# A change to a kernel

A Trainium2 kernel in Tile. Each change is traced through the code before it is run; then its result is given, and at the end why.

## The inputs

From the reference program:

~~~python
D_MODEL = 1024
BATCH = 1
SEQ = 256
DEPTH = 2
N_META = 16
LRU_WIDTH = 512
LRU_HEADS = 8
LRU_HEAD_DIM = LRU_WIDTH // LRU_HEADS
CONV_WIDTH = 4
LRU_C = 8.0
MLA_HEADS = 8
Q_LORA = 384
KV_LORA = 256
QK_NOPE = 64
QK_ROPE = 32
QK_DIM = QK_NOPE + QK_ROPE
V_DIM = 64
MLA_WIDTH = MLA_HEADS * V_DIM
ROPE_THETA = 10000.0
ATTN_BLOCK = 128
D_MIX = LRU_WIDTH + MLA_WIDTH
SPLIT_1 = LRU_WIDTH
SPLIT_2 = 2 * LRU_WIDTH
SPLIT_3 = 2 * LRU_WIDTH + Q_LORA
SPLIT_4 = 2 * LRU_WIDTH + Q_LORA + KV_LORA
D_IN = 2 * LRU_WIDTH + Q_LORA + KV_LORA + QK_ROPE
PEER_HEADS = 8
N_KEYS = 128
N_EXPERTS = N_KEYS * N_KEYS
PEER_TOPK = 16
D_QUERY = 256
D_SUBKEY = D_QUERY // 2
PEER_CHUNK = 128
EPS = 1e-6
NEG_INF = -1e30
kernel_name = "hymba_rglru_mla_peer_trunk"
~~~

The reference program's inputs, by name, type and shape:

~~~text
x: float32 [1, 256, 1024]
meta_tokens: float32 [16, 1024]
mix_norm_g: float32 [2, 1024]
w_in: float32 [2, 1024, 1696]
conv_w: float32 [2, 4, 512]
conv_b: float32 [2, 512]
lru_wa: float32 [2, 8, 64, 64]
lru_ba: float32 [2, 8, 64]
lru_wx: float32 [2, 8, 64, 64]
lru_bx: float32 [2, 8, 64]
lru_lambda: float32 [2, 512]
q_lora_norm_g: float32 [2, 384]
w_uq: float32 [2, 384, 768]
kv_lora_norm_g: float32 [2, 256]
w_ukv: float32 [2, 256, 1024]
q_head_norm_g: float32 [2, 96]
k_head_norm_g: float32 [2, 96]
lru_out_norm_g: float32 [2, 512]
attn_out_norm_g: float32 [2, 512]
w_out: float32 [2, 1024, 1024]
ffn_norm_g: float32 [2, 1024]
peer_wq: float32 [2, 1024, 2048]
peer_subkeys: float32 [2, 2, 128, 128]
peer_u: float32 [2, 16384, 1024]
peer_v: float32 [2, 16384, 1024]
~~~

## The kernel

This version passes the check below. Parts that the changes do not touch are left out, as marked.

~~~python
from contextlib import ExitStack
import itertools
import numpy as np
import concourse.bass as bass
import concourse.tile as tile
from concourse import mybir
F32 = mybir.dt.float32
F32R = mybir.dt.float32r
F16 = mybir.dt.float16
BF16 = mybir.dt.bfloat16
I32 = mybir.dt.int32
U32 = mybir.dt.uint32
AF = mybir.ActivationFunctionType
ALU = mybir.AluOpType
AX = mybir.AxisListType
PSUM = bass.MemoryType.PSUM
L = 2
D = 1024
S = 256
NM = 16
T = NM + S
TN = 128
H = 8
NK = 128
EPS = 1e-6
NEG = -1e30
ST = ((16, 128), (144, 128), (0, 128))
QT = ((16, 144), (144, 272))
C_MIX, C_FFN, C_CW, C_CB, C_BA, C_BX, C_LAM = 0, 8, 16, 32, 36, 40, 44
C_QL, C_KVL, C_LO, C_AO, C_QN, C_QR, C_KN, C_KR = 48, 51, 53, 57, 61, 62, 63, 64
NCOL = 65
K_ID, K_ONE, K_HS = 0, 128, 129
NCST = 146
M_COS, M_SIN, M_TRI, M_VM, M_SEL = 0, 272, 544, 672, 1184
NSEL = 10
NMST = M_SEL + 8 * NSEL
N_IN, N_OUT, N_WQ = 14, 8, 16
GSCALE = 1024.0
HQ = (1, 3, 0, 2)
WS = 1024.0
NSP = (48, 48)
NU = (2, 2)
UB = (((56, 126, 28),), ((54, 127, 20),))
PF = 7
XV = 6
WHOLE = {"uT": ((1, 5, 9, 13, 17), (1, 3, 6, 10, 14)), "v": ((15, 24, 33, 42, 51, 60), ())}
NHL = 3
ATT = ((3, 7), (1, 7))
LRU_AT = (1, 2, 3, 4)
LRU_FIRST = 0
PUMP = (1.5, 1.15, (1.0, 0.92))
PRI = 40
VEND = 127.0
NWARM = 48
NC2 = 112
def whole(w, l, b):
    return w in WHOLE and b // 2 in WHOLE[w][l]
def constants():
    c = np.zeros((128, NCST), np.float32)
    m = np.zeros((128, NMST), np.float32)
    s = np.zeros((32, 6, 128), np.float32)
    p = np.arange(128)
    c[:, K_ID:K_ID + 128] = np.eye(128, dtype=np.float32)
    c[:, K_ONE] = 1.0
    c[p, K_HS + p % 16] = 1.0
    freq = np.float32(10000.0) ** (-np.arange(16, dtype=np.float32) / np.float32(16))
    ang = (np.arange(T, dtype=np.float32)[None, :] * freq[p % 16][:, None]).astype(np.float32)
    sign = np.where(p % 32 < 16, -1.0, 1.0)[:, None]
    m[:, M_COS:M_COS + T] = np.cos(ang.astype(np.float64))
    m[:, M_SIN:M_SIN + T] = np.sin(ang.astype(np.float64)) * sign
    m[:, M_TRI:M_TRI + 128] = np.where(p[None, :] > p[:, None], NEG, 0.0)
    for h in range(H):
        m[16 * h:16 * h + 16, M_VM + 64 * h:M_VM + 64 * h + 64] = 1.0
    for b in range(4):
        m[p, M_SEL + NSEL * b + 1 + 2 * b + p // 64] = 1.0
        s[2 * b + p // 64, b, p] = 1.0
    for b in range(2):
        m[p, M_SEL + NSEL * (4 + b) + 1 + 4 * b + np.array(HQ)[p // 32]] = 1.0
        s[8 + 4 * b + np.array(HQ)[p // 32], 4 + b, p] = 1.0
    s[16:32] = s[0:16]
    m[:32, M_SEL + NSEL * 6 + 9] = 1.0
    m[:, M_SEL + NSEL * 7] = 1.0
    return c, m, s
def prep(i):
    i = {k: np.asarray(v) for k, v in i.items()}
    o = {}
    x = np.concatenate([i["meta_tokens"], i["x"][0]], axis=0)
    o["xT"] = x.T.reshape(8, 128, T).transpose(1, 0, 2)
    def blocks(w):
        l, k, n = w.shape
        return w.reshape(l, k // 128, 128, n // 128, 128).transpose(0, 3, 2, 1, 4).reshape(l, n // 128, 128, k)
    w = i["w_in"]
    o["w_in"] = blocks(np.concatenate(
        [w[:, :, 1408:1664]] + [w[:, :, 1664:1696]] * 4 + [w[:, :, 0:1024], w[:, :, 1024:1408]], axis=2))
    wo = i["w_out"].reshape(L, 2, 4, 128, 4, 2, 128).transpose(0, 1, 4, 3, 5, 2, 6)
    o["w_out"] = wo.reshape(L, 8, 128, D)
    o["wq"] = blocks(i["peer_wq"])
    u = i["peer_u"].reshape(L, 128, 128, 8, 128)
    o["uT"] = u.transpose(0, 2, 4, 3, 1).reshape(L, 128, 128, D)
    o["v"] = i["peer_v"].reshape(L, 128, 128, D).transpose(0, 2, 1, 3)
    o["ur"] = u.reshape(L, 128, 128, D).transpose(0, 2, 1, 3)
    def cols(v):
        return v.reshape(L, -1, 128).transpose(0, 2, 1)
    o["cols"] = np.concatenate([
        cols(i["mix_norm_g"]), cols(i["ffn_norm_g"]),
        i["conv_w"].reshape(L, 16, 128).transpose(0, 2, 1), cols(i["conv_b"]),
        cols(i["lru_ba"].reshape(L, 512)), cols(i["lru_bx"].reshape(L, 512)), cols(i["lru_lambda"]),
        cols(i["q_lora_norm_g"]), cols(i["kv_lora_norm_g"]), cols(i["lru_out_norm_g"]), cols(i["attn_out_norm_g"]),
        np.concatenate([i["q_head_norm_g"][:, :64]] * 2, axis=1)[:, :, None],
        np.concatenate([i["q_head_norm_g"][:, 64:]] * 4, axis=1)[:, :, None],
        np.concatenate([i["k_head_norm_g"][:, :64]] * 2, axis=1)[:, :, None],
        np.concatenate([i["k_head_norm_g"][:, 64:]] * 4, axis=1)[:, :, None],
    ], axis=2)
    def diag(w):
        d = np.zeros((L, 128, 4, 128), np.float32)
        for h in range(8):
            r = 64 * (h % 2)
            d[:, r:r + 64, h // 2, r:r + 64] = w[:, h]
        return d
    o["wa"] = diag(i["lru_wa"])
    o["wx"] = diag(i["lru_wx"])
    q = i["w_uq"].reshape(L, 3, 128, H, 96)
    o["uq"] = np.concatenate([q[..., :64].reshape(L, 3, 128, 512), q[..., HQ + tuple(4 + k for k in HQ), 64:].reshape(L, 3, 128, 256)], axis=3).transpose(0, 2, 1, 3)
    kv = i["w_ukv"].reshape(L, 2, 128, H, 128)
    o["ukv"] = np.concatenate([kv[..., :64].reshape(L, 2, 128, 512), kv[..., 64:].reshape(L, 2, 128, 512)], axis=3).transpose(0, 2, 1, 3)
    o["sk"] = i["peer_subkeys"].transpose(0, 3, 1, 2)
    o["cst"], o["mst"], o["sel"] = constants()
    return {k: np.ascontiguousarray(v) for k, v in o.items()}
def trunk(tc, a, out, dbg=None):
    nc = tc.nc
    V, A, P, G = nc.vector, nc.scalar, nc.tensor, nc.gpsimd
    def dma(o, i):
        nc.sync.dma_start(out=o, in_=i)
    def bc(ap, axis, n):
        ap = ap.unsqueeze(axis)
        s = list(ap.shape)
        s[axis] = n
        return ap.to_broadcast(s)
    def flat(ap):
        return ap.rearrange("p a b -> p (a b)")
    with ExitStack() as ctx:
        per = ctx.enter_context(tc.tile_pool(name="per", bufs=1))
        raw_p = ctx.enter_context(tc.tile_pool(name="raw", bufs=1))
        hl_p = ctx.enter_context(tc.tile_pool(name="hl", bufs=NHL))
        psp = ctx.enter_context(tc.tile_pool(name="psp", bufs=2, space=PSUM))
        PB = {"u": 2, "g": 2, "v": 4}
        def ps(tag):
            return psp.tile([128, 512], F32, name="ps_" + tag, tag=tag, bufs=PB[tag])
        def gathers(l):
            ng = (NM if l == 0 else 0) // 16 + NSP[l] // 16
            r = [(g, w) for g in range(ng) for w in range(2)]
            r = [(g, 0) for g in range(NU[l])] + [x for x in r if x[1] or x[0] >= NU[l]]
            return [(g, w, s) for g, w in r for s in range(16)]
        order = []
        for l in range(L):
            order += [("w_in", l, b) for b in range(N_IN)]
            order += [("w_out", l, b) for b in range(N_OUT)]
            order += [("wq", l, b) for b in range(N_WQ)]
            gs = gathers(l)
            for b in range(NK):
                order.append(("uT", l, b))
                want = sum(n * min(max(b - lo, 0) / (hi - lo), 1.0) for lo, hi, n in UB[l])
                while len(gathers(l)) - len(gs) < want:
                    order.append(("gather", l, gs.pop(0)))
            nv = len(gs)
            for b in range(NK):
                order.append(("v", l, b))
                while gs and nv - len(gs) < (b + 1) * nv / VEND:
                    order.append(("gather", l, gs.pop(0)))
        st = {"dma": 0, "conv": 0, "k": 0}
        raws, hls, hook = {}, {}, {}
        base = [raw_p.tile([128, D], F32, name="raw%d" % i) for i in range(PF)]
        free = [(i - PF, None, t) for i, t in enumerate(base)]
        heavy = ("uT", "v", "gather")
        def issue(n):
            while st["dma"] < min(n, len(order)):
                w, l, b = order[st["dma"]]
                ok = [f for f in free if f[1] is None or w in heavy and f[1] == l]
                if not ok:
                    return
                f = min(ok, key=lambda f: f[0])
                free.remove(f)
                t = f[2]
                if w == "gather":
                    hook["load"](t, *b)
                else:
                    dma(t, a[w][l, b])
                raws[st["dma"]] = f
                st["dma"] += 1
        def conv(n):
            while st["conv"] < min(n, len(order)):
                k = st["conv"]
                issue(len(order))
                f = raws.pop(k)
                r = f[2]
                st["conv"] += 1
                if whole(*order[k]):
                    hls[k] = (k,) + f[1:]
                    continue
                free.append((k,) + f[1:])
                if order[k][0] == "gather":
                    hook["step"](r, *order[k][2])
                    continue
                hi = hl_p.tile([128, D], F16, name="hi", tag="hi")
                lo = hl_p.tile([128, D], F16, name="lo", tag="lo")
                with tc.high_priority(offset=PRI):
                    A.activation(hi, r, AF.Copy, scale=WS)
                    V.scalar_tensor_tensor(out=lo, in0=r, scalar=WS, in1=hi, op0=ALU.mult, op1=ALU.subtract)
                hls[k] = (hi, lo)
        def ahead(k, n):
            while n:
                k += 1
                if k < len(order) and order[k][0] != "gather":
                    n -= 1
                elif k >= len(order):
                    break
            return k
        def block(kind, l, b):
            k = st["k"]
            while order[k][0] == "gather":
                k += 1
            assert order[k] == (kind, l, b), (order[k], kind, l, b)
            st["k"] = k + 1
            conv(ahead(k, NHL - 1) + 1)
            return hls.pop(k)
        def mm3(o, w, xhi, xlo, first=True, n=8, off=0):
            hi, lo = w
            for c in range(n):
                s = slice((off + c) * 128, (off + c) * 128 + 128)
                P.matmul(o, hi[:, s], xhi[:, c], start=first and c == 0, stop=False, skip_group_check=True)
                P.matmul(o, hi[:, s], xlo[:, c], start=False, stop=False, skip_group_check=True)
            for c in range(n):
                s = slice((off + c) * 128, (off + c) * 128 + 128)
                P.matmul(o, lo[:, s], xhi[:, c], start=False, stop=c == n - 1, skip_group_check=True)
        cst = per.tile([128, NCST], F32, name="cst")
        hT = per.tile([128, 8, T], F32, name="hT")
        idb = per.tile([128, 128], BF16, name="idb")
        nwt = per.tile([128, 2, 24], F32, name="nwt")
        iok = per.tile([128, 16, 16], F16, name="iok")
        iota = per.tile([128, 64, 2], F16, name="iota")
        ident = cst[:, K_ID:K_ID + 128]
        one = cst[:, K_ONE:K_ONE + 1]
        cols = [per.tile([128, NCOL], F32, name="col%d" % l) for l in range(L)]
        def area(tag, dt, shape=None, name=None):
            return per.tile(shape or [128, 8, T], dt, name=name or tag, tag=tag)
        def pow_rstd(o, i):
            p, n = i.shape
            xh, t = nwt[:p, 0, :n], nwt[:p, 1, :n]
            V.tensor_scalar(out=xh, in0=i, scalar1=-0.5, scalar2=None, op0=ALU.mult)
            V.tensor_scalar(out=o.bitcast(I32), in0=i.bitcast(I32), scalar1=-0.5, scalar2=1597463007.0, op0=ALU.mult, op1=ALU.add)
            for _ in range(3):
                if n == 1:
                    V.scalar_tensor_tensor(out=t, in0=o, scalar=xh, in1=o, op0=ALU.mult, op1=ALU.mult)
                else:
                    V.tensor_tensor(out=t, in0=o, in1=o, op=ALU.mult)
                    V.tensor_tensor(out=t, in0=t, in1=xh, op=ALU.mult)
                V.scalar_tensor_tensor(out=o, in0=t, scalar=1.5, in1=o, op0=ALU.add, op1=ALU.mult)
        def sums(pool, tag, items, m, bank="g", c0=0):
            sp = ps(bank)
            for i, (lt, x) in enumerate(items):
                P.matmul(sp[:m, c0:T], lt, x, start=i == 0, stop=i == len(items) - 1)
            r = pool.tile([m, T], F32, name="r" + tag, tag="rsum", bufs=2)
            A.activation(r[:, c0:], sp[:m, c0:T], AF.Copy)
            return r
        def columns(r, m, sl=ST, bank="g"):
            cp = ps(bank)
            for k, (t0, w) in enumerate(sl):
                P.transpose(cp[:, 16 * k:16 * k + m], r[:m, t0:t0 + w], ident[:m, :m])
            return cp.rearrange("p (a b) -> p a b", b=16)
        def fold(x, n):
            while n > 1:
                n //= 2
                V.tensor_tensor(out=x[:, 0:n], in0=x[:, 0:n], in1=x[:, n:2 * n], op=ALU.add)
            return [(one, x[:, 0])]
        def finish_rstd(r, width, pool, tag, bank="g", c0=0):
            nt = 2 if c0 else 3
            cp = columns(r, 1, ST[:nt], bank=bank)
            ms = pool.tile([128, 3], F32, name="ms", tag="ms" + tag)
            rs = pool.tile([128, 3], F32, name="rs", tag="rs" + tag)
            V.tensor_scalar(out=ms[:, :nt], in0=cp[:, 0:nt, 0], scalar1=1.0 / width, scalar2=EPS, op0=ALU.mult, op1=ALU.add)
            pow_rstd(rs[:, :nt], ms[:, :nt])
            return rs
        def rows(rs, o, c0=0):
            for k in (0, 1) if c0 else (2, 0, 1):
                t0, w = ST[k]
                P.transpose(o[:, t0:t0 + w], rs[:, k:k + 1].to_broadcast([128, 128]), ident)
        def hsplit(c, g, hh, hl, sq, c0=0):
            h = hT[:, c, c0:]
            A.activation(hh[:, c, c0:], h, AF.Copy, scale=g)
            V.scalar_tensor_tensor(out=hl[:, c, c0:], in0=h, scalar=g, in1=hh[:, c, c0:], op0=ALU.mult, op1=ALU.subtract)
            A.activation(sq[:, c, c0:], h, AF.Square)
        def mixing(l, col, hh, hl, sq):
            SQ_H = [(one, sq[:, c]) for c in range(8)]
            C0 = NM if l else 0
            with tc.tile_pool(name="mix", bufs=1) as mp:
                def mt(shape, dt, name, bufs=1, tag=None):
                    return mp.tile(shape, dt, name=name, tag=tag or name, bufs=bufs)
                mst = mt([128, NMST], F32, "mst")
                sel0 = mt([32, 6, 128], F32, "sel0")
                sel = mt([32, 6, 128], F32R, "sel")
                trib = mt([128, 128], BF16, "trib")
                wax = mt([128, 2, 4, 128], F32, "wax")
                wa, wx = wax[:, 0], wax[:, 1]
                uq = mt([128, 3, 768], F32, "uq")
                ukv = mt([128, 2, 1024], F32, "ukv")
                sl = lambda j: mst[:, M_SEL + NSEL * j:M_SEL + NSEL * j + NSEL]
                xl = mt([128, 4, T + 3], F32, "xl")
                xc = mt([128, 4, T], F32, "xc")
# ... lines 309 to 340 left out
                def w_in(b):
                    w = block("w_in", l, b)
                    c0 = C0 if b >= 7 else 0
                    o = ps("v")[:, c0:T]
                    mm3(o, w, hh[:, :, c0:], hl[:, :, c0:])
                    return o
                def evac(o, dst, c0=0):
                    V.tensor_tensor(out=dst, in0=o, in1=rbs[:, c0:], op=ALU.mult)
                def conv1d(c):
                    A.activation(xc[:, c], xl[:, c, 0:T], AF.Identity, scale=col[:, C_CW + c:C_CW + c + 1], bias=col[:, C_CB + c:C_CB + c + 1])
                    for k in range(1, 4):
                        V.scalar_tensor_tensor(out=xc[:, c], in0=xl[:, c, k:T + k], scalar=col[:, C_CW + 4 * k + c:C_CW + 4 * k + c + 1], in1=xc[:, c], op0=ALU.mult, op1=ALU.add)
# ... lines 353 to 356 left out
                def lru_gate(c):
                    for k, wg in enumerate((wa, wx)):
                        o = ps("g")[:, :T]
                        P.matmul(o, wg[:, c], xc[:, c])
                        A.activation(ri[:, k, c], o, AF.Tanh, scale=0.5, bias=hb[:, 4 * k + c:4 * k + c + 1])
                    th = ri[:, 0, c]
                    A.activation(at[:, c], th, AF.Tanh, scale=c4[:, 1, c:c + 1], bias=c4[:, 1, c:c + 1])
                    A.activation(tn[:, c], th, AF.Tanh, scale=c4[:, 0, c:c + 1], bias=c4[:, 0, c:c + 1])
                def lru_a(c):
                    A.activation(ri[:, 0, c], ri[:, 0, c], AF.Exp, scale=c4[:, 0, c:c + 1], bias=c4[:, 0, c:c + 1])
                    V.scalar_tensor_tensor(out=at[:, c], in0=ri[:, 0, c], scalar=1.0, in1=at[:, c], op0=ALU.add, op1=ALU.mult)
                    V.tensor_scalar(out=at[:, c], in0=at[:, c], scalar1=1.0, scalar2=None, op0=ALU.add)
                    A.activation(bt[:, c], at[:, c], AF.Square)
                    V.scalar_tensor_tensor(out=ri[:, 1, c], in0=ri[:, 1, c], scalar=1.0, in1=xc[:, c], op0=ALU.add, op1=ALU.mult)
                    V.scalar_tensor_tensor(out=bt[:, c], in0=bt[:, c], scalar=1.0, in1=tn[:, c], op0=ALU.add, op1=ALU.mult)
                zg = mt([128, 6, T], F32, "zg")
                def zevac(o, j, gc):
                    c0 = C0 if j >= 3 else 0
                    z = mt([128, T], F32, "z", 2)[:, c0:]
                    evac(o, z, c0)
                    A.activation(zg[:, j, c0:], z, AF.Copy, scale=col[:, gc:gc + 1])
                    A.activation(zs[:, j % 3, c0:], z, AF.Square)
                kr = zg[:, 2]
# ... lines 380 to 386 left out
                def uk(b):
                    o = ps("g")[:, :T]
                    for k in range(2):
                        P.matmul(o, ukv[:, k, b * 128:b * 128 + 128], zg[:, k], start=k == 0, stop=k == 1)
                    A.activation(kg[:, b], o, AF.Copy, scale=col[:, C_KN:C_KN + 1])
                    A.activation(ksq[:, b], o, AF.Square)
                cosb, sinb = mst[:, M_COS:M_COS + T], mst[:, M_SIN:M_SIN + T]
                swap = [(i + 16) % 32 for i in range(32)]
                def rope(x, c0=0):
                    s = mt([128, T], F32, "ropes", 2)[:, c0:]
                    V.stream_shuffle(s, x, swap)
                    V.tensor_tensor(out=s, in0=s, in1=sinb[:, c0:], op=ALU.mult)
                    V.tensor_tensor(out=x, in0=x, in1=cosb[:, c0:], op=ALU.mult)
                    return s
# ... lines 401 to 410 left out
                rows(rs, rb)
                A.activation(rbs, rb[:, :T], AF.Copy, scale=1.0 / WS)
                zevac(o0, 0, C_KVL)
                zevac(o1, 1, C_KVL + 1)
                dma(sel0, a["sel"])
                dma(uq, a["uq"][l])
                def xin(c):
                    evac(w_in(3 + c), xl[:, c, 3:T + 3])
                    conv1d(c)
# ... lines 420 to 455 left out
                V.tensor_copy(rk2[:, :, 0:16], rk)
                V.tensor_tensor(out=rk2[:, :, 16:32], in0=rk, in1=rk2[:, :, 0:16], op=ALU.subtract)
                lru_gate(1)
                xin(3)
# ... lines 460 to 464 left out
                def lru_b():
# ... lines 466 to 475 left out
                    for c in range(4):
                        t = mt([128, T], F32, "nt", 2, tag="ropes")[:, C0:]
                        V.scalar_tensor_tensor(out=t, in0=tn[:, c, C0:], scalar=col[:, C_LO + c:C_LO + c + 1], in1=yr["rb"][:, C0:T], op0=ALU.mult, op1=ALU.mult)
                        A.activation(mh[:, c, C0:], t, AF.Copy)
                        V.tensor_tensor(out=ml[:, c, C0:], in0=t, in1=mh[:, c, C0:], op=ALU.subtract)
                        if c % 2:
                            yield
                lg = lru_b()
                def gate(c):
                    evac(w_in(7 + c), gg[:, c, C0:], C0)
# ... lines 486 to 521 left out
                for b in (4, 5, 0, 1, 2, 3):
# ... lines 523 to 525 left out
                    if b < 4:
                        for e in range(2):
                            r = slice(64 * e, 64 * e + 64)
                            A.activation(qx[r, 2 * b + e, C0:], o[r], AF.Copy, scale=col[r, C_QN:C_QN + 1])
                    else:
                        A.activation(qr[:, b - 4, C0:], o, AF.Copy, scale=col[:, C_QR:C_QR + 1])
                        sn = rope(qr[:, b - 4, C0:], C0)
                        for q in range(4):
                            r = slice(32 * q, 32 * q + 32)
                            V.tensor_tensor(out=qx[r, HQ[q] + 4 * (b - 4), C0:], in0=qr[r, b - 4, C0:], in1=sn[r], op=ALU.add)
                    A.activation(qsq[:, b, C0:], o, AF.Square)
                A.activation(flat(bt), flat(bt), AF.Sqrt, scale=-0.25)
                A.activation(eb, bt[:, :, 0], AF.Exp, scale=0.0)
                nq = 3 if l == 0 else 2
                qr_ = sums(mp, "q", [(sl(7), zs[:, 0, C0:])] + [(sl(j), qsq[:, j, C0:]) for j in (4, 5, 0, 1, 2, 3)], NSEL, c0=C0)
# ... lines 541 to 551 left out
                for k, (t0, w) in enumerate(((0, 0), ST[0], ST[1])):
# ... lines 553 to 558 left out
                    else:
                        A.activation(v[:, k], o, AF.Copy, scale=rkv[:, k - 1:k])
                for _ in range(LRU_FIRST):
                    next(lg)
# ... lines 563 to 565 left out
                def att_out(n, O, rsum, k, t0):
# ... lines 567 to 571 left out
                    pow_rstd(ors[:n, k:k + 1], oss[:n, k:k + 1])
                    A.activation(o2, on, AF.Copy, scale=ors[:n, k:k + 1])
                    yield
                    tp = ps("g")
                    for c in range(4):
                        P.transpose(tp[:, c * n:c * n + n], o2[:, c * 128:c * 128 + 128], ident[:n, :n])
                    for c in range(4):
                        g = col[:, C_AO + c:C_AO + c + 1]
                        A.activation(mh[:, 4 + c, t0:t0 + n], tp[:, c * n:c * n + n], AF.Copy, scale=g)
                        V.scalar_tensor_tensor(out=ml[:, 4 + c, t0:t0 + n], in0=tp[:, c * n:c * n + n], scalar=g, in1=mh[:, 4 + c, t0:t0 + n], op0=ALU.mult, op1=ALU.subtract)
                def w_out_half(b, half, then=None):
                    w = block("w_out", l, 4 * half + b)
                    for m in range(2):
                        o = ps("u" if half else "v")[:, C0:T]
                        mm3(o, w, mh[:, 4 * half:, C0:], ml[:, 4 * half:, C0:], n=4, off=4 * m)
                        V.scalar_tensor_tensor(out=hT[:, 2 * b + m, C0:], in0=o, scalar=1.0 / WS, in1=hT[:, 2 * b + m, C0:], op0=ALU.mult, op1=ALU.add)
                        if then:
                            then(2 * b + m)
                        yield
                def fills():
                    for b in range(4):
                        yield from w_out_half(b, 0)
# ... lines 594 to 596 left out
                if l == 0:
# ... lines 598 to 608 left out
                    V.tensor_reduce(out=mx, in_=sv, axis=AX.X, op=ALU.max)
                    V.tensor_tensor(out=p0, in0=sv, in1=bc(mx, 2, 16), op=ALU.subtract)
                    V.tensor_tensor(out=p0, in0=p0, in1=bc(rq[:16, 0, 2], 2, 16), op=ALU.mult)
                    A.activation(p0, p0, AF.Exp)
# ... lines 613 to 618 left out
                    O = ps("u")
# ... lines 620 to 622 left out
                for k, (q0, q1) in enumerate(QT):
# ... lines 624 to 626 left out
                    O = ps("u")
                    Ss = {}
                    def score(h):
                        if h >= 8:
                            return
                        s_ = ps("v")
                        Ss[h] = s_
                        P.matmul(s_[:, :q1], qx[:, h, q0:q1], kx[:, h, 0:q1], start=True, stop=False, skip_group_check=True)
                        P.matmul(s_[:, q0:q1], idb, trib, start=False, stop=True, skip_group_check=True)
                    def soft(h):
                        s_ = Ss[h]
                        V.reduce_max(out=mx[:, h:h + 1], in_=s_[:, :q1], axis=AX.X)
                        V.tensor_tensor(out=mx[:, h:h + 1], in0=mx[:, h:h + 1], in1=rq[:, 1, k, h:h + 1], op=ALU.mult)
                        A.activation(Pm[:, h, :q1], s_[:, :q1], AF.Exp, scale=rq[:, 0, k, h:h + 1], bias=mx[:, h:h + 1], accum_out=sm[:, h:h + 1])
                    pts = {}
                    def pv_t(h):
                        nt = k + 1
                        tp = ps("g")
                        for i in range(nt):
                            P.transpose(tp[:, i * 128:i * 128 + 128], Pm[:, h, 16 + i * 128:144 + i * 128], ident)
                        pt = next(pts_)
                        V.tensor_copy(pt[:, :nt * 128], tp[:, :nt * 128])
                        pts[h] = pt
                    def pv_m(h):
                        pt = pts.pop(h)
                        for i in range(k + 1):
                            P.matmul(O[:, h * 64:h * 64 + 64], pt[:, i * 128:i * 128 + 128], v[:, 1 + i, h * 64:h * 64 + 64], start=h == 0 and i == 0, stop=False, skip_group_check=True)
                    for h in range(3):
                        score(h)
                    for h in range(8):
                        if h == ATT[k][0] and late:
                            next(late[0])
                        if h == ATT[k][1] and late:
                            next(late.pop(0), None)
                        soft(h)
# ... lines 662 to 664 left out
                        if h >= 2:
                            pv_m(h - 2)
                        if k == 0 and h in LRU_AT:
                            next(lg, None)
                    pv_t(7)
# ... lines 670 to 690 left out
                def then(c):
                    hsplit(c, col[:, C_FFN + c:C_FFN + c + 1], hh, hl, sq, C0)
                for b in range(4):
                    for _ in w_out_half(b, 1, then):
                        pass
                w = block("wq", l, 0)
                o = ps("v")[:, C0:T]
                mm3(o, w, hh[:, :, C0:], hl[:, :, C0:])
                rs = finish_rstd(sums(mp, "h", fold(sq[:, :, C0:], 8), 1, c0=C0), D, per, "p", c0=C0)
            return hh, hl, rs, o
        def topk16(w, src, tv, ti):
            V.max(out=tv[:, 0:8], in_=src)
            V.max_index(out=ti[:, 0:8], in_max=tv[:, 0:8], in_values=src)
            V.match_replace(out=w, in_to_replace=tv[:, 0:8], in_values=src, imm_value=-3.0e38)
            yield 0.6
            V.max(out=tv[:, 8:16], in_=w)
            V.max_index(out=ti[:, 8:16], in_max=tv[:, 8:16], in_values=w)
            yield 0.4
        def select_idx(al, tv, ti, nh, scale, res):
            cd = al([nh, NC2], F32)
            wk = al([2, 128], F32)
# ... lines 712 to 746 left out
            ga = al([nh, 16], F32)
            V.tensor_tensor(out=ga, in0=bv, in1=bc(bv[:, :, 0], 2, 16), op=ALU.subtract)
            A.activation(ga, ga, AF.Exp)
            V.tensor_reduce(out=sm, in_=ga, axis=AX.X, op=ALU.add)
            V.reciprocal(sm, sm)
            if scale != 1.0:
                V.tensor_scalar(out=sm, in0=sm, scalar1=scale, scalar2=None, op0=ALU.mult)
            V.tensor_tensor(out=ga, in0=ga, in1=bc(sm, 2, 16), op=ALU.mult)
            res["ga"], res["ix"] = ga, ix
            yield 0.9
        def peer(l, col, hh, hl, rs, wq0):
            with tc.tile_pool(name="peer", bufs=1) as pp:
                SD = S - NSP[l]
                NF = NK * S - 768
                flata = pp.tile([128, NF], F32, name="act")
# ... lines 762 to 764 left out
                NG = len(toks)
                PS = NF - NG * (128 + 32 + 16)
                cur, cur_end = [PS], [NF]
                def al(shape, dt):
                    n = int(np.prod(shape))
                    e = n // 2 if dt == F16 else n
                    r = flata[:, cur[0]:cur[0] + e]
                    cur[0] += (e + 7) // 8 * 8
                    assert cur[0] <= cur_end[0]
                    if dt != F32:
                        r = r.bitcast(dt)
                    if len(shape) == 1:
                        return r
                    nm = "abcd"[:len(shape)]
                    return r.rearrange("p (%s) -> p %s" % (" ".join(nm), " ".join(nm)), **{nm[i]: shape[i] for i in range(len(shape) - 1)})
# ... lines 780 to 798 left out
                def norm_gen():
                    for c in range(8):
                        t = hn[:, c % 2]
                        V.scalar_tensor_tensor(out=t[:, C0:], in0=hT[:, c, C0:], scalar=col[:, C_FFN + c:C_FFN + c + 1], in1=rbs[:, C0:], op0=ALU.mult, op1=ALU.mult)
                        A.activation(hnh[:, c, C0:], t[:, C0:], AF.Copy)
                        V.tensor_tensor(out=hnl[:, c, C0:], in0=t[:, C0:], in1=hnh[:, c, C0:], op=ALU.subtract)
                        A.activation(xn[:, c], t[:, NM:NM + SD], AF.Copy)
                        if l == 0:
                            A.activation(hns[:, c, 0:16], t[:, 0:16], AF.Copy)
                        if SD < S:
                            A.activation(hns[:, c, n0g:NG * 16], t[:, NM + SD:T], AF.Copy)
                        yield 0.7
# ... lines 811 to 816 left out
                gtab = pp.tile([128, D], F32, name="gtab")
# ... lines 818 to 820 left out
                credit = [0.0]
                def pump(budget):
                    credit[0] = min(credit[0] + budget, 4.0)
                    while credit[0] > 0 and bgq:
                        try:
                            c = next(bgq[0])
                            if c is None:
                                break
                            credit[0] -= c
                        except StopIteration:
                            bgq.pop(0)
                def drain():
                    while bgq:
                        try:
                            next(bgq[0])
                        except StopIteration:
                            bgq.pop(0)
                def top_head(t, h):
                    for q in range(2):
                        yield from topk16(tw[:, q], sc[:, t, h, q * 128:q * 128 + 128], tv[t][:, h, q], ti[t][:, h, q])
                def dense_sel(t):
# ... lines 842 to 844 left out
                    cur[0] = c0
                    if t == 1 and SD < S:
                        if l:
                            V.tensor_scalar(out=comb[:, 1], in0=flat(r["ix"][:, 1]), scalar1=128.0 * l, scalar2=None, op0=ALU.add)
                        V.scalar_tensor_tensor(out=comb[:, 0].bitcast(I32), in0=comb[:, 1] if l else flat(r["ix"][:, 1]), scalar=128.0, in1=flat(r["ix"][:, 0]), op0=ALU.mult, op1=ALU.add)
                        A.activation(comb[:, 1], flat(r["ga"]), AF.Copy, scale=1.0 / GSCALE)
                        for g in range(n0g // 16, NG):
                            p = toks[g] - NM - 128
# ... lines 853 to 856 left out
                    for k, srct in enumerate((r["ix"][:, 0], r["ix"][:, 1], r["ga"])):
# ... lines 858 to 862 left out
                        else:
                            V.tensor_copy(gh[:, s], bc(tp[:, 0:128], 2, 2))
                            V.tensor_tensor(out=gl[:, s], in0=tp[:, 0:128], in1=gh[:, s, 0], op=ALU.subtract)
                        yield 0.3
                prog = {"u": 0, "t": 0, "b": PUMP[1]}
                oh = {}
                def gates():
                    prog["b"] = PUMP[2][l]
                    for e in range(NK * SD + 2 * D + 512, PS - D, D):
                        free.append((st["conv"] - 1, l, flata[:, e:e + D]))
                    oh["a"] = area("gx", F16, [128, 2, 2, 8, 128], "oha")
                    oh["b"] = area("gy", F16, [128, 2, 2, 8, 128], "ohb")
                    NB = SD // 8
                    iob = bc(iota, 1, 8)
                    def pairs(ap):
                        return ap.rearrange("p t (j e) -> p t j e", e=2)
                    def onehot(b):
                        s = slice(b * 8, b * 8 + 8)
                        oa, oe = oh["a"][:, b % 2, 0], oh["a"][:, b % 2, 1]
                        ob = oh["b"][:, b % 2]
                        V.tensor_tensor(out=pairs(oa), in0=iob, in1=bc(i1T[:, s], 2, 64), op=ALU.is_equal)
                        yield 0.6
                        V.tensor_tensor(out=pairs(oe), in0=iob, in1=bc(i2T[:, s], 2, 64), op=ALU.is_equal)
                        yield 0.6
                        V.tensor_tensor(out=pairs(ob[:, 0]), in0=pairs(oe), in1=bc(gh[:, s], 2, 64), op=ALU.mult)
                        yield 0.6
                        for t in range(8):
                            A.activation(ob[:, 1, t], oe[:, t], AF.Copy, scale=gl[:, b * 8 + t:b * 8 + t + 1])
                    def mm(b):
                        oa, ob = oh["a"][:, b % 2, 0], oh["b"][:, b % 2]
                        r = []
                        for s in range(2):
                            g = ps("v")
                            for t in range(4):
                                for k in range(2):
                                    P.matmul(g[:, t * 128:t * 128 + 128], oa[:, s * 4 + t], ob[:, k, s * 4 + t], start=t == 0 and k == 0, stop=t == 3 and k == 1, skip_group_check=True)
                            r.append(g)
                        return r
                    def mult(b, gs):
                        J = prog["u"]
                        for s, g in enumerate(gs):
                            t0 = b * 8 + s * 4
                            gv = g.rearrange("p (t j) -> p j t", t=4)
                            av = act[:, 0:J, t0:t0 + 4]
                            V.scalar_tensor_tensor(out=av, in0=av, scalar=1.0 / GSCALE, in1=gv[:, 0:J], op0=ALU.mult, op1=ALU.mult)
                            if J < NK:
                                A.activation(act[:, J:NK, t0:t0 + 4], gv[:, J:NK], AF.Copy, scale=1.0 / GSCALE)
                        prog["t"] = (b + 1) * 8
                        yield 0.14 + J * 8 / 960.0
                    for b in range(NB + 1):
# ... lines 913 to 935 left out
                def sparse():
# ... lines 937 to 940 left out
                    def rows_of(g):
                        hr = hrs[g % 2 if g < NU[l] else 2 + g % 2]
                        for c in range(0, 8, 4):
                            tp = ps("g")
                            for k in range(4):
                                A.activation(stage[:, k * 128:k * 128 + 128].rearrange("p (h t) -> p h t", h=8), bc(hns[:, c + k, g * 16:g * 16 + 16], 1, 8), AF.Copy)
                            for k in range(4):
                                P.transpose(tp[:, k * 128:k * 128 + 128], stage[:, k * 128:k * 128 + 128], ident)
                            A.activation(hr[:, c * 128:c * 128 + 512], tp, AF.Copy)
                        return hr
                    def reduce(g, acc):
                        tp = ps("g")
                        for c in range(8):
                            P.matmul(tp[:, c * 16:c * 16 + 16], acc[:, c * 128:c * 128 + 128], cst[:, K_HS:K_HS + 16], start=c == 0, stop=True, skip_group_check=True)
                        ht = hT[:, :, toks[g]:toks[g] + 16]
                        V.tensor_tensor(out=ht, in0=ht, in1=tp[:, 0:128].rearrange("p (c t) -> p c t", c=8), op=ALU.add)
                    seq = gathers(l)
                    first = 16 * NU[l]
                    hrg, accs = {}, None
                    for n, (g, w, s) in enumerate(seq):
                        if n == first:
                            hr2 = area("gx", F32, [128, 2, D], "hr2")
                            hrs[2:] = [hr2[:, 0], hr2[:, 1]]
                            accs = area("gy", F32, [128, 2, D], "acc2")
                        if s == 0:
                            for m in seq[n:n + 32:16]:
                                if m[1] == 0 and m[0] not in hrg and (n >= first or m[0] < NU[l]):
                                    hrg[m[0]] = rows_of(m[0])
                        hr, dot = hrg.get(g), dots[:, g]
                        acc = accs[:, g % 2] if w else None
                        t = yield
                        while fin:
                            reduce(*fin.pop())
                        if w == 0:
                            keep = V.scalar_tensor_tensor(out=t, in0=t, scalar=1.0, in1=hr, op0=ALU.mult, op1=ALU.mult, accum_out=dot[:, s:s + 1])
                        elif s == 0:
                            keep = V.tensor_scalar(out=acc, in0=t, scalar1=dot[:, 0:1], scalar2=None, op0=ALU.mult)
                        else:
                            keep = V.scalar_tensor_tensor(out=acc, in0=t, scalar=dot[:, s:s + 1], in1=acc, op0=ALU.mult, op1=ALU.add)
                        tc.keep_in_program_order(keep)
                        if s == 15 and w == 0:
                            A.activation(dot, dot, AF.Gelu)
                            V.tensor_tensor(out=dot, in0=dot, in1=eg[g], op=ALU.mult)
                        elif s == 15:
                            fin.append((g, acc))
                    while fin:
                        reduce(*fin.pop())
                def load(t, g, w, s):
                    assert g in ready
                    tab = a["v" if w else "ur"].rearrange("l j i d -> (l j i) d")
                    G.indirect_dma_start(out=t, out_offset=None, in_=tab, in_offset=bass.IndirectOffsetOnAxis(ap=ei[g][:, s:s + 1], axis=0))
                def step(t, g, w, s):
                    if "gen" not in hook:
                        hook["gen"] = sparse()
                        next(hook["gen"])
                    try:
                        hook["gen"].send(t)
                    except StopIteration:
                        del hook["gen"]
                hook["load"], hook["step"] = load, step
                bgq.append(norm_gen())
                for h in range(8):
                    qh = qT[:, h % 2]
                    for q in range(2):
                        if h == 0 and q == 0:
                            o = wq0
                        else:
                            w = block("wq", l, 2 * h + q)
                            o = ps("v")[:, C0:T]
                            mm3(o, w, hh[:, :, C0:], hl[:, :, C0:])
                        A.activation(qh[:, q, C0:], o, AF.Copy, scale=1.0 / WS)
                        if l == 0:
                            V.scalar_tensor_tensor(out=q16[:, q, h], in0=o[:, 0:16], scalar=1.0 / WS, in1=rbs[:, 0:16], op0=ALU.mult, op1=ALU.mult)
                        pump(PUMP[0])
                    o = ps("u")
                    for t in range(2):
                        for q in range(2):
                            s = t * 2 + q
                            P.matmul(o[:, s * 128:s * 128 + 128], qh[:, q, NM + t * 128:NM + 128 + t * 128], sk[:, q], start=s == 0, stop=True, skip_group_check=True)
                    for t in range(2):
                        A.activation(sc[:, t, h], o[:, t * 256:t * 256 + 256], AF.Copy, scale=rs[:, t:t + 1])
                        bgq.append(top_head(t, h))
                if l == 0:
                    bgq.append(sparse_top())
                bgq += [dense_sel(0), dense_sel(1), gates()]
                xh, xlo = hnh[:, :, NM:NM + SD], hnl[:, :, NM:NM + SD]
                gt2 = pp.tile([128, 2, SD], F32, name="gt2")
                for j in range(NK):
                    w = block("uT", l, j)
                    if j % 2 == 0:
                        o2 = ps("u")
                    oj = o2[:, (j % 2) * SD:(j % 2) * SD + SD]
                    raw = whole("uT", l, j)
                    if raw:
                        for c in range(8):
                            P.matmul(oj, w[2][:, c * 128:c * 128 + 128], xn[:, c], start=j % 2 == 0 and c == 0, stop=c == 7, skip_group_check=True)
                        free.append(w)
                    else:
                        mm3(oj, w, xh, xlo, first=j % 2 == 0)
                    if j % 2:
                        td = prog["t"]
                        assert not (raw and td)
                        ov = o2[:, 0:2 * SD].rearrange("p (j t) -> p j t", j=2)
                        if td < SD:
                            A.activation(act[:, j - 1:j + 1, td:SD], ov[:, :, td:SD], AF.Gelu, scale=1.0 if raw else 1.0 / WS)
                        if td:
                            A.activation(gt2[:, :, 0:td], ov[:, :, 0:td], AF.Gelu, scale=1.0 / WS)
                            V.tensor_tensor(out=act[:, j - 1:j + 1, 0:td], in0=act[:, j - 1:j + 1, 0:td], in1=gt2[:, :, 0:td], op=ALU.mult)
                        prog["u"] = j + 1
                    pump(prog["b"] - prog["t"] / 960.0 + (1.6 if raw else 0.0))
                drain()
                pv = [ps("v") for _ in range(4)]
                ww = area("hn", F16, [128, 4, 2, 2, SD], "ww")
                def wsplit(j):
                    if whole("v", l, j):
                        A.activation(act[:, j:j + 2], act[:, j:j + 2], AF.Copy, scale=WS)
                        return
                    b = j // 2 % 4
                    A.activation(ww[:, b, 0], act[:, j:j + 2], AF.Copy)
                    V.tensor_tensor(out=ww[:, b, 1], in0=act[:, j:j + 2], in1=ww[:, b, 0], op=ALU.subtract)
                wsplit(0)
                wsplit(2)
                free.append((st["conv"] - 1, l, gtab))
                nx = 0
                for j in range(NK):
                    w = block("v", l, j)
                    if j % 2 and j + 3 < NK:
                        wsplit(j + 3)
                        if nx < XV and (j + 5) * SD >= nx * D + D:
                            free.append((st["conv"] - 1, l, flata[:, nx * D:nx * D + D]))
                            nx += 1
                    wh, wl = ww[:, j // 2 % 4, 0, j % 2], ww[:, j // 2 % 4, 1, j % 2]
                    if whole("v", l, j):
                        for c in range(8):
                            o = pv[c // 2][:, (c % 2) * SD:(c % 2) * SD + SD]
                            P.matmul(o, w[2][:, c * 128:c * 128 + 128], act[:, j], start=False, stop=False, skip_group_check=True)
                        free.append(w)
                        continue
                    hi, lo = w
                    def mv(c, k):
                        o = pv[c // 2][:, (c % 2) * SD:(c % 2) * SD + SD]
                        s = slice(c * 128, c * 128 + 128)
                        P.matmul(o, (hi, hi, lo)[k][:, s], (wh, wl, wh)[k], start=j == 0 and k == 0 and c % 2 == 0, stop=j == NK - 1 and k == 2, skip_group_check=True)
                    if j < NK - 1:
                        for k in range(3):
                            for c in range(8):
                                mv(c, k)
                    else:
                        for c in range(8):
                            for k in range(3):
                                mv(c, k)
                return pv
        if True:
            dma(cols[0], a["cols"][0])
            V.memset(idb, 0.0)
            wm = ps("v")
            for _ in range(NWARM):
                P.matmul(wm[:, 0:128], idb, idb, start=True, stop=True, skip_group_check=True)
            for c in range(0, 8, 2):
                dma(hT[:, c:c + 2], a["xT"][:, c:c + 2])
            dma(cst, a["cst"])
            issue(2)
            dma(cols[1], a["cols"][1])
            V.tensor_copy(idb, ident)
            hx, sq = area("gx", F16, [128, 2, 8, T], "hgx"), area("gy", F32)
            hh, hl = hx[:, 0], hx[:, 1]
            for c in range(8):
                hsplit(c, cols[0][:, C_MIX + c:C_MIX + c + 1], hh, hl, sq)
            G.iota(flat(iota), pattern=[[1, 128]], base=0, channel_multiplier=0, allow_small_or_imprecise_dtypes=True)
            G.iota(iok, pattern=[[1, 16], [0, 16]], base=0, channel_multiplier=0, allow_small_or_imprecise_dtypes=True)
            for l in range(L):
                hh, hl, rs, wq0 = mixing(l, cols[l], hh, hl, sq)
                if dbg is not None:
                    dma(dbg["h%d" % l], hT)
                pv = peer(l, cols[l], hh, hl, rs, wq0)
                if l + 1 < L:
                    hx, sq = area("gx", F16, [128, 2, 8, T], "hgx"), area("gy", F32)
                    hh, hl = hx[:, 0], hx[:, 1]
                for c in range(8):
                    sd = S - NSP[l]
                    hd = hT[:, c, NM:NM + sd]
                    V.scalar_tensor_tensor(out=hd, in0=pv[c // 2][:, (c % 2) * sd:(c % 2) * sd + sd], scalar=1.0 / WS, in1=hd, op0=ALU.mult, op1=ALU.add)
                    if l + 1 < L:
                        hsplit(c, cols[l + 1][:, C_MIX + c:C_MIX + c + 1], hh, hl, sq)
                    elif c % 2:
                        dma(out[:, c - 1:c + 1], hT[:, c - 1:c + 1, NM:T])
def build(arrays, dbg=False):
    import concourse.bacc as bacc
    nc = bacc.Bacc("TRN2", target_bir_lowering=False, num_devices=1)
    aps = {k: nc.dram_tensor(k, v.shape, F32, kind="ExternalInput").ap() for k, v in arrays.items()}
    out = nc.dram_tensor("outT", (128, 8, S), F32, kind="ExternalOutput").ap()
    d = {"h%d" % l: nc.dram_tensor("h%d" % l, (128, 8, T), F32, kind="ExternalOutput").ap() for l in range(L)} if dbg else None
    with tile.TileContext(nc) as tc:
        trunk(tc, aps, out, d)
    return nc
def kernel(**inputs):
    from concourse.bass_utils import run_bass_kernel_spmd
    arrays = prep(inputs)
    nc = build(arrays)
    r = run_bass_kernel_spmd(nc, [arrays], core_ids=[0])
    o = r.results[0]["outT"]
    return np.ascontiguousarray(o.transpose(2, 1, 0).reshape(1, S, D))
~~~

## The check

Each version is built for the chip and then run in the instruction-level simulator with its race detector on. The run must end, and the outputs must be finite and agree with the reference within bounds. A version can fail by a data race, a semaphore race, a deadlock, NaN or inf, wrong values, a read of memory that it has not written, or a refusal by the build. The simulator fills memory that was never written with NaN and refuses most reads of bytes that still belong to an earlier tile. Tile gives a tile its slot at its first write; tiles of one tag take their slots in the order in which the code first writes them, while other ready work may be reordered; a deadlock over slots is found when the kernel is built.

## Change 1, to the kernel above

~~~diff
--- before.py
+++ after.py
@@ -43,8 +43,9 @@
 UB = (((56, 126, 28),), ((54, 127, 20),))
 PF = 7
 XV = 6
-WHOLE = {"uT": ((1, 5, 9, 13, 17), (1, 3, 6, 10, 14)), "v": ((15, 24, 33, 42, 51, 60), ())}
+WHOLE = {"uT": ((), ()), "v": ((15, 24, 33, 42, 51, 60), ())}
 NHL = 3
+LOW_POOL = (40, 34)
 ATT = ((3, 7), (1, 7))
 LRU_AT = (1, 2, 3, 4)
 LRU_FIRST = 0
@@ -53,6 +54,8 @@
 VEND = 127.0
 NWARM = 48
 NC2 = 112
+def pooled(w, l, b):
+    return w == "wq" and b % 2 == 1 or w == "uT" and b % 2 == 0 and b < LOW_POOL[l]
 def whole(w, l, b):
     return w in WHOLE and b // 2 in WHOLE[w][l]
 def constants():
@@ -205,7 +208,8 @@
                 lo = hl_p.tile([128, D], F16, name="lo", tag="lo")
                 with tc.high_priority(offset=PRI):
                     A.activation(hi, r, AF.Copy, scale=WS)
-                    V.scalar_tensor_tensor(out=lo, in0=r, scalar=WS, in1=hi, op0=ALU.mult, op1=ALU.subtract)
+                    E = G if pooled(*order[k]) else V
+                    E.scalar_tensor_tensor(out=lo, in0=r, scalar=WS, in1=hi, op0=ALU.mult, op1=ALU.subtract)
                 hls[k] = (hi, lo)
         def ahead(k, n):
             while n:
@@ -1047,7 +1051,7 @@
                             A.activation(gt2[:, :, 0:td], ov[:, :, 0:td], AF.Gelu, scale=1.0 / WS)
                             V.tensor_tensor(out=act[:, j - 1:j + 1, 0:td], in0=act[:, j - 1:j + 1, 0:td], in1=gt2[:, :, 0:td], op=ALU.mult)
                         prog["u"] = j + 1
-                    pump(prog["b"] - prog["t"] / 960.0 + (1.6 if raw else 0.0))
+                    pump(prog["b"] - prog["t"] / 960.0 + (1.15 if pooled("uT", l, j - 1) else 0.0))
                 drain()
                 pv = [ps("v") for _ in range(4)]
                 ww = area("hn", F16, [128, 4, 2, 2, SD], "ww")
~~~

### Trace

1. The diff, hunk by hunk.
- `WHOLE["uT"]` becomes `((), ())`: all uT blocks of both layers go through the `hi`/`lo` split. `LOW_POOL = (40, 34)` is new.
- `pooled(w, l, b)` is new: odd wq blocks, and even uT blocks below 40 or 34.
- `conv`: `lo` of a pooled block is written by `G` instead of `V`; tag `lo`, 3 slots, [128, 1024] F16.
- `pump`: the raw bonus 1.6 becomes 1.15 on iterations where `pooled("uT", l, j - 1)`.

2. Emptied tuples. `b // 2 in WHOLE[w][l]` with `()` is False, so `raw` is False for every j. `conv` then never keeps a uT slot; it reaches `free.append((k,) + f[1:])`. In the j loop `free.append(w)` sits inside `if raw`, so no slot is returned twice. `w` is `(hi, lo)` and `mm3` unpacks two. For j = 2 (raw before) `first=True` makes c = 0 use `start`; j = 3 writes columns 208 to 415 of the same bank with start False. 2 × 208 = 416 columns fit 512. The even j clears the bank's bits, so the odd j overwrites and then accumulates. Closed.

3. Scale of those blocks. Before, raw used Gelu scale 1.0; now `scale=1.0 if raw else 1.0 / WS` gives 1/1024, matching `hi` scaled by `WS`. The gt2 branch uses 1/WS too. `assert not (raw and td)` cannot fire. `xn` is still written by `norm_gen` but has no printed uT reader; an unread write costs nothing in value. Closed.

4. Are `hnh`/`hnl` written before j = 0? `norm_gen()` is first in `bgq`, 8 × 0.7 = 5.6 credits; sixteen pumps of 1.5 in wq give 24. It is finished before uT, unchanged.

5. Arguments of `pooled`. Gathers leave `conv` at `continue` before the call, and `order[k]` is otherwise a three-tuple. k = wq b 0: V; b 1: G. uT l = 0: 0, 2, ..., 38 on G, 40 onward on V. l = 1: up to 32. In the pump, j = 0 gives b = -1, and -1 % 2 is 1, so False; j = 39 gives 38, True; j = 41 gives 40, False.

6. Is the G operation legal? Operands are `r` (raw F32 tile, SBUF), `hi` and `lo` (hl pool, SBUF), with an immediate scalar. No PSUM operand, so the GpSimd ban on PSUM is respected. Base tiles and flata slices both start at partition 0. The Trainium skill does not say whether this opcode exists on GpSimd; it describes that engine running two-input elementwise operations. This stays a residual risk. The result r·1024 − hi is the same fp32 arithmetic, then rounded to F16.

7. Ordering. `hi` is written by ACT and read by G; Tile tracks this. `lo` of block k + 3 reuses the slot of k only after its matmuls. Writers of `lo` alternate V and G, but first writes follow code order: wq 0 (V), wq 1 (G), wq 2 (V). Each needs only its own raw, its `hi` and a slot freed by earlier matmuls, and no earlier matmul needs a later `lo`. The G queue also carries `indirect_dma_start`. A gather waits for `ei` and for its slot's last readers, all traced earlier; a pooled `lo` waits on earlier work as well. No cycle. The GpSimd page warns that cores are not ordered across partitions; here each core reads partitions written by ACT or DMA, each under a semaphore. VectorE sharing the port pair with GpSimd is an exclusive lock, costing time only.

8. Pump pace against `assert g in ready`. Old uT bonus in l = 0: ten iterations × 1.6 = 16, the last at j = 35. New: 20 × 1.15 = 23, last at 39. Cumulative: j = 3, 3.2 old and 2.3 new; j = 11, 6.4 and 6.9; j = 29 (l = 0), 12.8 and 17.25. In l = 1, 17 × 1.15 = 19.55 against 16. The first gather follows uT 57 (l = 0) or 55 (l = 1); with 7 base slots plus two extra flata slots and 2 blocks ahead it is issued around j = 44 to 48. By then the new credit is larger, so selection is traced no later. The 4.0 cap could clip, but the largest single budget is 2.3 and leftover after a loop is at most zero unless a generator yields None or `bgq` runs empty. Parts of dense_sel, gates and sparse are left out, so their temporaries cannot be checked.

9. Earlier gates. `mult` takes `J = prog["u"]`; columns below J are scaled, the rest are filled by ACT, and later pairs multiply through gt2 with `td`. Any J gives the same product. `area("gx")` follows the last wq read of hh/hl in code, since gates join `bgq` after the wq loop. The two `free.append` regions, e = 29184 and 30208, end at 31232, below PS = 31296 (l = 0). Closed.

10. Weighing. No fault was found. The riskiest new access is GpSimd writing `lo` from `r` while the slot is later refilled; it closes because Tile tracks `r`, `hi` and `lo` as tiles, and `free` only reuses the slot after the traced readers. What remains is opcode support on GpSimd and the unseen selection lines. The forecast is a pass.

Verdict before the run: it passes the check (chance of passing: 83 in 100).

### Result

The version was refused by the build.

~~~text
ValueError: I-1682: Engine Pool is invalid for TensorScalarPtr instruction. Must be DVE. A scalar_tensor_tensor runs only on the Vector engine (DVE), and the compiler refuses the program. Use nc.vector.scalar_tensor_tensor
  line 698, in mixing: for _ in w_out_half(b, 1, then):
  line 587, in w_out_half: w = block("w_out", l, 4 * half + b)
  line 228, in block: conv(ahead(k, NHL - 1) + 1)
  line 212, in conv: E.scalar_tensor_tensor(out=lo, in0=r, scalar=WS, in1=hi, op0=ALU.mult, op1=ALU.subtract)
~~~

## Trying a fix

The message says that Pool cannot run a `TensorScalarPtr` instruction: `scalar_tensor_tensor` belongs to the Vector engine alone. Step 6 had left this opcode as a residual risk. The setting line is `E = G if pooled(*order[k]) else V`. The build meets it at `block("w_out", l, 4 * half + b)` with b = 3 and half = 1, block 7: `ahead` reaches two blocks on, so `conv` converts wq 1, the first pooled block. All pooled uT blocks would fail likewise; no other printed `G` call uses this opcode. A repair that keeps the subtraction on GpSimd needs a form it runs, such as `tensor_tensor`, whose operand is already r·1024. Scaling `r` in place on ScalarE supplies that without a new tile, and avoids relying on a scalar opcode on Pool.

~~~diff
--- before.py
+++ after.py
@@ -209,6 +209,9 @@
                 with tc.high_priority(offset=PRI):
                     A.activation(hi, r, AF.Copy, scale=WS)
-                    E = G if pooled(*order[k]) else V
-                    E.scalar_tensor_tensor(out=lo, in0=r, scalar=WS, in1=hi, op0=ALU.mult, op1=ALU.subtract)
+                    if pooled(*order[k]):
+                        A.activation(r, r, AF.Copy, scale=WS)
+                        G.tensor_tensor(out=lo, in0=r, in1=hi, op=ALU.subtract)
+                    else:
+                        V.scalar_tensor_tensor(out=lo, in0=r, scalar=WS, in1=hi, op0=ALU.mult, op1=ALU.subtract)
                 hls[k] = (hi, lo)
         def ahead(k, n):
~~~

`hi` is read from `r` before the in-place scaling, and WS = 1024 is a power of two, so the difference is unchanged before rounding to F16. The next load into the slot waits for the GpSimd read. No space is added. Remaining risks are the mixed F32 and F16 operands on Pool, and the changed pump pace meeting the left-out selection lines or `assert g in ready`, which the refusal hid. Both look modest, so a pass is expected. Chance of passing: 85 in 100.

The patched version passed the check.

The run confirms that the build accepts the patch and that the results pass; the patched version was not run on a chip. The patch cures the fault: the subtraction of pooled blocks stays on GpSimd. It gives up the fused operation: ScalarE makes a second pass over `r`, and `lo` waits for it. The emptied tuples, the pump bonus and the pooled blocks were run only together, so none is proven alone.

## Why change 1 failed

The deciding rule is the build's, as its message states it: an engine must accept the exact instruction, and this fused form with a scalar and two operations belongs to VectorE. The Trainium skill describes `TENSOR_TENSOR` on GpSimd, which is what the patch uses for the subtraction. Before the change, `conv` named `V` directly, and that protected every converted block.

On a chip. The build refuses this version, so no program exists and nothing reaches a chip.

The trace in hindsight. Step 6 went wrong. It asked "Is the G operation legal?", checked memory spaces and start partitions, and then leaned on GpSimd running two-input elementwise operations. The page's case is `TENSOR_TENSOR`; an instruction with a scalar, `op0` and `op1` is another one. The step left the opcode open as "a residual risk". Step 10 named the opcode again, but called the refilled slot of `r` the riskiest access and forecast a pass, although a refusal over the opcode comes before anything runs.

The printed code gave a warning, though no proof: each printed `scalar_tensor_tensor` before the change is on `V`, while the printed calls on `G` are only `iota` and `indirect_dma_start`. The change thus put a new compute opcode on `G`.

The recounted numbers of steps 2, 8 and 9 hold. Step 3 is wrong in one clause: a uT reader of `xn` is still printed, the matmul under `if raw`; it is only never reached once `WHOLE["uT"]` is empty. This does not change the outcome.

To carry over. When a change moves an instruction to another engine, check that exact instruction for that engine, not just its memory and partitions. Support for `tensor_tensor` on GpSimd does not carry over to `scalar_tensor_tensor`, which the build accepts only on the Vector engine.
